# A change to a kernel

A Trainium2 kernel in raw Bass. Each change is traced through the code before it is run; then its result is given, and at the end why.

## The inputs

From the reference program:

~~~python
D_MODEL = 1024
BATCH = 1
SEQ = 1024
DEPTH = 1
EPS = 1e-6
POOL_WINDOWS = (2, 4, 8, 16)
POOL_GROUP = D_MODEL // 8
POOL_WIDTH = len(POOL_WINDOWS) * POOL_GROUP
DIL_PAIRS = ((128, 1), (512, 4), (2048, 16))
DIL_HEADS_PER_GROUP = 4
DIL_HEADS = len(DIL_PAIRS) * DIL_HEADS_PER_GROUP
DIL_HEAD_DIM = 64
DIL_QKV_WIDTH = DIL_HEADS * DIL_HEAD_DIM
DIL_OUT_WIDTH = DIL_HEADS_PER_GROUP * DIL_HEAD_DIM
REL_BUCKETS = 32
REL_MAX_DIST = 2048
SB_HEADS = 4
SB_HEAD_DIM = 128
SB_WIDTH = SB_HEADS * SB_HEAD_DIM
SB_BLOCK = 128
S5_WIDTH = D_MODEL // 2
S5_CH = 16
S5_GROUPS = S5_WIDTH // S5_CH
S5_STATE = 64
FFN_HIDDEN = ((8 * D_MODEL + 3 * 256 - 1) // (3 * 256)) * 256
N_BRANCHES = 4
IN_WIDTH = POOL_WIDTH + 3 * DIL_QKV_WIDTH + 3 * SB_WIDTH + S5_WIDTH
BRANCH_WIDTHS = (POOL_WIDTH, DIL_OUT_WIDTH, SB_WIDTH, S5_WIDTH)
BRANCH_WIDTH = sum(BRANCH_WIDTHS)
DN_HEAD_DIM = 128
DN_WIDTH = D_MODEL // 2
DN_HEADS = DN_WIDTH // DN_HEAD_DIM
SHORT_CONV = 4
GLA_VAL_DIM = 128
def setup_inputs(seed=0):
    out = dict(first_inputs(seed))
    for name, value in second_inputs(seed + 1).items():
        if name != "x":
            out[name + "_2"] = value
    return out
def setup_inputs(seed=0):
    import zlib
    import numpy as np
    out = dict(_drawn_inputs(seed))
    spreads = {}
    factors = {'pool_scale': 3.018,
     's5_a_re': 200.0,
     's5_a_im': 62.72,
     's5_log_dt': 64.0,
     's5_b_re': 64.0,
     's5_b_im': 64.0,
     's5_c_re': 64.0,
     's5_c_im': 64.0,
     'ffn_norm_g': 2.955}
    for name, (base, spread) in spreads.items():
        noise = np.random.default_rng([zlib.crc32(name.encode()), seed]).standard_normal(out[name].shape)
        drawn = base * np.exp(spread * noise) if base else spread * noise
        out[name] = jnp.asarray(drawn.astype(out[name].dtype))
    for name, factor in factors.items():
        out[name] = (out[name] * factor).astype(out[name].dtype)
    return out
~~~

## The kernel

This version passes the check below. Parts that the changes do not touch are left out, as marked.

~~~python
import math
import numpy as np
import concourse.bass as bass
from concourse import mybir
from concourse.alu_op_type import AluOpType as ALU
F32 = mybir.dt.float32
F32R = mybir.dt.float32r
I32 = mybir.dt.int32
ACT = mybir.ActivationFunctionType
AXX = mybir.AxisListType.X
T = 1024
NEG = -1.0e30
# ... lines 13 to 34 left out
def shape_constants():
    c = {}
    i = np.arange(128)
    c["ident"] = np.eye(128, dtype=np.float32)
# ... lines 39 to 42 left out
    lev = -((i[:, None] % 2 == 1) & (i[None, :] == i[:, None] - 1)).astype(np.float32)
    c["lev"] = np.concatenate([lev] + [(i[:, None] >> l == i[None, :] >> l).astype(np.float32) for l in range(1, 7)], 1)
# ... lines 45 to 48 left out
    for g, w in enumerate((2, 4, 8, 16)):
# ... lines 50 to 53 left out
    for g, d in enumerate(DILS):
# ... lines 55 to 140 left out
TB = 4 * T
SHARED = {
    "parts_hi": "xn_hi gx_hi ys5_hi yp_hi yd_hi ysb_hi mx_hi hn_hi f1_hi ln0_hi ox_hi ln1_hi f2_hi",
    "parts_lo": "xn_lo gx_lo ys5_lo yp_lo yd_lo ysb_lo mx_lo hn_lo f1_lo ln0_lo ox_lo ln1_lo f2_lo",
    "pe_sums": "x_ss f1_ss rfin_ss ln0_s ln0_ss ln1_s ln1_ss ln2_s ln2_ss ln2_total gn_ss unit_ss ada_mm bias_mm pool_mm G_mm",
    "pe_turned": "s5_ut s5_wt s5_yt yd_t dil_vT sb_vT abt_t tok kt_t gl_kT",
# ... lines 147 to 154 stand in the diff
    "ln_x": "ln0_x ln1_x ln2_x",
    "ln_dve": "ln0_c ln1_c ln2_c ln0_mu ln1_mu ln2_mu ln2_rest ln2_sum ln2_d ln2_var ln0_w ln0_add ln1_add ln2_add",
    "ln_m": "ln0_m ln1_m",
    "sums_x": "x2 f1_x x1 f2_x",
# ... lines 159 to 168 left out
    "sb_pe": "sb_s sb_e sb_o",
    "sb_act": "sb_q0 sb_q sb_v sb_l sb_hi sb_w sb_ones",
    "sb_dve": "sb_sp sb_acc sb_z sb_vt sb_k sb_mo",
    "proj_act": "sm raw2 conv_silu z_out v_raw gqk put",
# ... lines 173 to 179 stand in the diff
    "gla_pe": "gl_g gl_at gl_s gl_o",
    "gla_act": "gl_a gl_l gl_e gl_kdt gl_oc",
    "gla_dve": "gl_d gl_kd gl_att gl_S gl_z gn_z gn_d",
}
# ... lines 184 to 198 left out
    def give(self, kind, *which):
        return self.count(kind, which, 1)
# ... lines 201 to 205 left out
    def then_inc(self, *a):
        return self
    def activation(self, *a, **k):
        return self
# ... lines 210 to 225 left out
    def scalar_tensor_tensor(self, *a, **k):
        return self
    def tensor_copy(self, *a, **k):
        return self
    def tensor_reduce(self, *a, **k):
        return self
    def tensor_scalar(self, *a, **k):
        return self
    def tensor_tensor(self, *a, **k):
        return self
    def tensor_tensor_scan(self, *a, **k):
        return self
    def transpose(self, *a, **k):
        return self
# ... lines 240 to 242 left out
    def wait_ge(self, kind, *which):
        if (kind, which) == (self.own, (0,)):
            return
        name, value = self.signals.at(kind, which)
        if value > self.past.get(name, 0):
            self.e.wait_ge(self.signals.sems[name], value)
            self.past[name] = value
    def step(self):
        self.n += 1
        return self.signals.give(self.own, self.n)
# ... lines 253 to 273 left out
def build(nc, A, out, scr, spill, bsc, hid):
    from contextlib import ExitStack
    ctx = ExitStack()
    with ctx:
        sig = Signals(lambda kind: ctx.enter_context(nc.semaphore(kind)))
        give, land = sig.give, sig.land
        named = [0]
        def mem(name, addr, shape, dt=F32):
            named[0] += 1
            h = nc.alloc_sbuf_tensor_at(f"{name}_{named[0]}", list(shape), dt, offset=addr)
            return h[tuple(slice(None) for _ in shape)]
        def tile(name, addr, dt=F32):
            return mem(name, addr, [128, T], dt)
# ... lines 287 to 293 left out
        ident = mem("ident", base + 1728, [128, 128])
# ... lines 295 to 297 left out
        ones = mem("ones", base + 2752, [128, 128])
# ... lines 299 to 358 left out
        def half_steps(pe, i, ps, xs, hf, order=None, done=True, signal=None):
            s, kt = place(i), PLAN[i][3]
            pe.wait_ge("w_lo", i)
            for at, k in enumerate(order or range(kt)):
                hi, lo, ready = xs[k]
                pe.wait_ge(*ready[hf])
                for n, (w, x) in enumerate(((whis, hi), (whis, lo), (wlos, hi))):
# ... lines 366 to 369 left out
        def product_steps(pe, ring, name, ft, xs, *until, k0=0, order=None):
# ... lines 371 to 376 left out
            for at, k in enumerate(order or range(kt)):
                hi, lo, ready = xs[k]
                pe.wait_ge(*ready)
                for n, (w, x) in enumerate(((whis, hi), (whis, lo), (wlos, hi))):
# ... lines 381 to 389 left out
        def sum_over_partitions(pe, ps, x, first, last, *signal):
            for h in range(2):
                ins = pe.e.matmul(ps[:, h * 512:(h + 1) * 512], ones, x[:, h * 512:(h + 1) * 512], start=first, stop=last)
            if signal:
                ins.then_inc(*give(*signal))
        def transposed(pe, ps, src, n, *signal):
            for j in range(n):
                ins = pe.e.transpose(ps[:, j * 128:(j + 1) * 128], src[:, j * 128:(j + 1) * 128], ident)
            ins.then_inc(*give(*signal))
        def inverse_root(act, dst, src, n, signal, tables=True):
# ... lines 400 to 402 left out
            act.e.activation(dst, src, ACT.Ln, scale=1.0 / n, bias=epsc).then_inc(*give(signal[0] + "_ln", *signal[1:]))
            act.wait_ge(signal[0] + "_ln", *signal[1:])
            act.e.activation(dst, dst, ACT.Exp, scale=-0.5).then_inc(*give(*signal))
# ... lines 406 to 422 left out
        def input_sp(sp):
# ... lines 424 to 435 left out
            sp.e.dma_start(ident, A["c_ident"]).then_inc(*land("c_ident"))
# ... lines 437 to 442 left out
        def input_pe(pe):
            total = psum.take(pe, [2], "x_ss", ("xn_rstd_ln", 1))
            pe.wait_ge("c_ones")
            for k in range(8):
                pe.wait_ge("x_sq", k, 0)
                pe.e.matmul(total[:, half[0]], ones, xtmp[k % 3][:, half[0]], start=(k == 0), stop=(k == 7)).then_inc(*give("x_ss", k, 0))
# ... lines 449 to 451 left out
            for k in range(8):
                next(steps[0])
                next(steps[1])
                if 3 <= k < 7:
                    pe.wait_ge("x_add", k - 3)
                    pe.e.matmul(total[:, half[1]], ones, squared[2 * k - 6], start=(k == 3), stop=(k == 6)).then_inc(*give("x_ss", k - 3, 1))
            pe.wait_ge("c_hot")
            pe.wait_ge("c_relb")
            rows = psum.take(pe, [3], "bias", ("bias_row", 1))
# ... lines 461 to 495 left out
        def input_dve(dve):
            dve.e.memset(ones, 1.0).then_inc(*give("c_ones"))
# ... lines 498 to 520 left out
            for g in range(3):
                dve.wait_ge("bias_mm", g)
                dve.wait_ge("c_pen")
                rows = psum.of("bias")[0:4, 512 * g:512 * g + 384] if g < 2 else psum.of("bias2")[0:4, 0:384]
# ... lines 525 to 628 left out
        def s5_coefficients(dve):
# ... lines 630 to 635 left out
            for m in (1, 2, 4):
                a, o = slice(1, m + 1), slice(m + 1, 2 * m + 1)
                bro = lambda x: x[:, m:m + 1, :].to_broadcast([128, m, 16])
# ... lines 639 to 649 left out
            b3 = lambda x: x.unsqueeze(2).to_broadcast([128, 16, 16])
# ... lines 651 to 678 left out
        for hf in range(2):
            turned = [(f"ut{hf}{fl}{x}", 1) for fl in range(2) for x in range(2)]
            SLOTS += turned + [(f"wt{hf}{n}", 1) for n in range(2)] if hf else [(f"wt{hf}{n}", 1) for n in range(2)] + turned
            SLOTS += [(f"turn{hf}", 7), (f"sin{hf}", 7), (f"rot{hf}", 7)]
            SLOTS += [(f"y{hf}{fl}", 1) for fl in range(2)]
# ... lines 684 to 695 left out
        def beside_pe(pe):
            def stream():
                for p, (name, ft) in enumerate(BESIDE):
# ... lines 699 to 752 left out
        def s5_pe(pe):
# ... lines 754 to 757 left out
            for hf in range(2):
                pk = [psum.take(pe, (pA, pB)[gl], f"s5k{hf}{gl}", ("s5_ks", hf, gl)) for gl in range(2)]
                pe.wait_ge("s5_cl", hf)
                for n in range(8):
                    i = 8 * hf + n
                    for gl in range(2):
                        rows = slice(64 * gl, 64 * gl + 64)
                        for m, (w, x) in enumerate(((Br, CL[0]), (Bi, CL[1]))):
                            ins = pe.e.matmul(pk[gl][0:16, 128 * n:128 * n + 128], w[rows, i, :],
# ... lines 767 to 769 left out
            for hf in range(2):
                def turned_inputs():
                    for fl in range(2):
                        f = 2 * hf + fl
                        dst = work[3 + fl]
# ... lines 775 to 777 left out
                        for q in range(8):
                            ins = pe.e.transpose(ps[:, 128 * q:128 * q + 128], U[:, f, q::8], ident)
                        ins.then_inc(*give("s5_ut", f, 0))
                        beside(f"ut{hf}{fl}0")
# ... lines 782 to 784 left out
                        beside(f"ut{hf}{fl}1")
# ... lines 786 to 794 left out
                for n in range(2):
                    pe.wait_ge("s5_wT", hf, n)
                    for q in range(8):
                        for gl in range(2):
                            ins = pe.e.matmul(pbu[n][64 * gl:64 * gl + 64, 128 * q:128 * q + 128], WT[n][:, q, 64 * gl:64 * gl + 64],
                                              Ug[:, 2 * q + gl, :], start=True, stop=True)
# ... lines 801 to 803 left out
                for fl in range(2):
                    f = 2 * hf + fl
                    ps = psum.take(pe, (pA, pB)[fl], f"s5y{f}", ("s5_yc", f, 1))
                    pe.wait_ge("s5_h", hf, 1)
                    for j in range(4):
                        for gl in range(2):
                            rows = slice(64 * gl, 64 * gl + 64)
                            n = 4 * fl + j
# ... lines 812 to 826 left out
        def s5_act(act):
# ... lines 828 to 835 left out
            for hf in range(2):
                for gl in range(2):
                    act.wait_ge("s5_kmm", hf)
                    g = slice(16 * hf + gl, 16 * hf + 16, 2)
                    act.e.copy(Ks[:, g, :], psum.of(f"s5k{hf}{gl}")[0:16, :].rearrange("p (a b) -> p a b", a=8)).then_inc(*give("s5_ks", hf, gl))
# ... lines 841 to 846 left out
            for hf in range(2):
                def turned_inputs():
                    for fl in range(2):
# ... lines 850 to 857 left out
                        act.e.copy(Ug[:, 8 * fl:8 * fl + 8, :], v8(psum.of(f"s5ut{f}1"))).then_inc(*give("s5_ug", f))
# ... lines 859 to 872 left out
                for fl in range(2):
                    f = 2 * hf + fl
                    act.wait_ge("s5_h", hf, 1)
                    for gl in range(2):
                        act.wait_ge("s5_y", f)
                        act.e.copy(work[fl].rearrange("p (t j g c) -> p g t j c", t=8, j=4, g=2)[:, gl, :, :, :],
                                   psum.of(f"s5y{f}").rearrange("p (g j t c) -> p g t j c", g=2, j=4, t=8)[:, gl, :, :, :]).then_inc(*give("s5_yc", f, gl))
# ... lines 880 to 1341 left out
        def dil_pe(pe):
# ... lines 1343 to 1358 left out
            def values(g, blk):
# ... lines 1360 to 1363 left out
                for h in range(4):
                    pe.wait_ge("dil_e", u, h)
                    for k in range(W // 128):
                        c0 = 256 - W + 128 * k
# ... lines 1368 to 1465 left out
        def dil_dve(dve):
# ... lines 1467 to 1471 left out
            def scores(g, blk):
# ... lines 1473 to 1485 left out
                if g == 2:
                    dve.wait_ge("c_blk")
                    dve.e.tensor_tensor(S[:, :, cs], S[:, :, cs], blkm.unsqueeze(1).to_broadcast([128, 4, 128]), ALU.add).then_inc(*dve.step())
# ... lines 1489 to 1562 left out
        def combine_act(act):
            i = begin_act(act, "w_in", 22)
            for g in range(3):
                act.wait_ge("comb_e", g)
                act.e.activation(dE[:, g, :, :], dE[:, g, :, :], ACT.Exp).then_inc(*give("comb_x", g))
# ... lines 1568 to 1578 left out
        def combine_dve(dve, beside):
# ... lines 1580 to 1597 left out
            for g in range(3):
# ... lines 1599 to 1602 left out
                for h in range(4):
                    v = dR[:, g, :, 64 * h:64 * h + 64]
                    dve.e.tensor_tensor(v, v, dE[:, g, :, HN_[h]:HN_[h] + 1].to_broadcast([128, 8, 64]), ALU.mult).then_inc(*dve.step())
# ... lines 1606 to 1714 left out
        def sb_act(act):
            def scores(u):
# ... lines 1717 to 1723 left out
                act.e.activation(t1[:, cs], t1[:, cs], ACT.Exp, scale=-1.0).then_inc(*act.step())
                act.wait_ge(*act.last)
                act.e.activation(t1[:, cs], t1[:, cs], ACT.Ln, bias=1.0).then_inc(*give("sb_l", n))
# ... lines 1727 to 1731 left out
            def weights(u):
# ... lines 1733 to 1735 left out
                if u["first"]:
                    act.wait_ge(*last_e)
                    act.e.activation(t1[:, cs], z[:, cs], ACT.Exp).then_inc(*give("sb_w", n))
                else:
                    act.wait_ge("sb_z", n)
                    act.e.activation(t1[:, cs], t1[:, cs], ACT.Exp).then_inc(*give("sb_w", n))
# ... lines 1742 to 2395 left out
        def tap(act, v, i):
# ... lines 2397 to 2399 left out
            act.e.activation(GCB[v], GSG[v][:, FPAD:], ACT.Identity, scale=vec("fconv", 88 + ft), bias=vec("fconv_b", ft)).then_inc(*give("f2_tap", v, i))
        def ffn2_act(act):
            _, _, ga, ba = COMB[1]
# ... lines 2403 to 2408 left out
            for n, (i, v) in enumerate(plain):
# ... lines 2410 to 2445 left out
            for c, k0, n in PARTS:
                for ft in range(16 if c == LAST else 8):
                    if ft < 8:
                        begin_act(act, "w_down2", ft, k0)
                    if c == 0:
# ... lines 2451 to 2458 left out
                        act.e.activation(X1[:, ft, :], X1[:, ft, :], ACT.Identity, scale=ga[:, ft:ft + 1], bias=ba[:, ft:ft + 1]).then_inc(*give("res", ft))
# ... lines 2460 to 2463 left out
        def ffn2_dve(dve):
# ... lines 2465 to 2482 left out
            for n, (i, v) in enumerate(plain):
# ... lines 2484 to 2541 left out
        COMB = [[comb[:, 32 * n + 8 * j:32 * n + 8 * j + 8] for j in range(4)] for n in range(2)]
# ... lines 2543 to 2551 left out
        def comb_dve(dve):
            for n, (g, o, sc, sh) in enumerate((("ln0_g", "ln0_b", sc_a, sh_a), ("ln1_g", "ln1_b", sc_f, sh_f))):
                gs, bs, ga, ba = COMB[n]
# ... lines 2555 to 2560 left out
                dve.e.tensor_scalar(ba, vec(o, 0, 8), ALPHA, None, ALU.mult).then_inc(*give("cmb", n))
        def ln_sum_pe(pe, ln, hf, total, ready):
            ps = bank.take(pe, [6], f"{ln}_s{hf}", (f"{ln}_mu", hf))
            pe.wait_ge(*ready, hf)
            pe.e.matmul(ps, ones, total[:, half[hf]], start=True, stop=True).then_inc(*give(f"{ln}_s", hf))
        def ln_square(ln, k, hf):
            return ltmp[int(ln[2])][k % 4][:, half[hf if hf else k // 4]]
        def ln_square_pe(pe, ln, k, hf):
# ... lines 2569 to 2571 left out
            pe.e.matmul(bank.of(f"{ln}_ss{hf}"), ones, ln_square(ln, k, hf), start=(k == 0), stop=(k == 7)).then_inc(*give(f"{ln}_ss", k, hf))
        def ln_total_pe(pe, ln):
            ps = bank.take(pe, [7], f"{ln}_ss0", (f"{ln}_root_ln", 0))
            pe.wait_ge(f"{ln}_add", 7)
            pe.e.matmul(ps, ones, ln_square(ln, 0, 0), start=True, stop=True).then_inc(*give(f"{ln}_ss", 7, 0))
# ... lines 2577 to 2606 left out
        def ln_last_act(act, ln, k, hf, X):
            x = X[:, k, half[hf]]
            act.wait_ge(f"{ln}_x", k, hf)
            if ln == "ln2":
                act.e.activation(x, x, ACT.Identity, scale=vec("ln2_g", k), bias=vec("ln2_b", k)).then_inc(*give("xo", k, hf))
# ... lines 2612 to 2615 left out
            act.e.activation(modulated(k, hf), x, ACT.Identity, scale=gs[:, k:k + 1], bias=bs[:, k:k + 1]).then_inc(*give(f"{ln}_m", k, hf))
# ... lines 2617 to 2648 left out
        def ln0_sum_pe(pe, hf):
            ps = bank.take(pe, [7], f"ln0_s{hf}", ("ln0_mu", hf))
            pe.wait_ge("t1_sum", 7, hf)
            pe.e.matmul(ps, ones, tail_sum[hf], start=True, stop=True).then_inc(*give("ln0_s", hf))
        def ln0_rfin_pe(pe, hf):
            ps = bank.take(pe, [6], f"rfin{hf}", ("rfin_ln", hf))
            pe.wait_ge("t1_add", 7, hf)
            pe.e.matmul(ps, ones, tail_sq[:, half[hf]], start=True, stop=True).then_inc(*give("rfin_ss", hf))
        ln0_squares = L0[0][0:4] + between[9:13]
        def ln0_total_pe(pe):
            ps = bank.take(pe, [7], "ln0_ss0", ("ln0_w", 0))
            pe.wait_ge("ln0_add", 7)
            pe.e.matmul(ps, ones, ln0_squares[0], start=True, stop=True).then_inc(*give("ln0_ss", 7, 0))
# ... lines 2662 to 2665 left out
        def ln0_square_pe(pe, k, hf):
# ... lines 2667 to 2669 left out
            pe.e.matmul(bank.of(f"ln0_ss{hf}"), ones, L0[hf][k % 4], start=(k == 0), stop=(k == 7)).then_inc(*give("ln0_ss", k, hf))
# ... lines 2671 to 2683 left out
        def ln0_last_act(act, k, hf):
            gs, bs = COMB[0][0:2]
            t = L0[hf][k % 4]
            act.wait_ge("cmb", 0)
# ... lines 2688 to 2690 left out
            act.e.activation(t, X2[:, k, half[hf]], ACT.Identity, scale=gs[:, k:k + 1], bias=bs[:, k:k + 1]).then_inc(*give("ln0_m", k, hf))
# ... lines 2692 to 2779 left out
        m_addr = heap
        upper = mem("upper", y_at + 2 * TB, [128, 128])
        mS = mem("mS", y_at + 8704, [128, 128])
        mT = mem("mT", y_at + 9216, [128, 128])
# ... lines 2784 to 2793 stand in the diff
        wk = [tile("wk", wk_at + n * TB) for n in range(4)]
        VT = [mem("VT", heap + n * TB, [128, 8, 128]) for n in range(4)]
        O0 = PLAN.index(("w_o", 0, 0, 8))
        at_heap, at_ft, at_g, at_a = (lambda n: heap + n * TB), (lambda n: ft_at + n * TB), (lambda n: ft_at + (8 + n) * TB), y_at + TB
# ... lines 2798 to 2807 left out
        WK_AT = {u[0:2]: n for n, u in enumerate(WK_USES)}
# ... lines 2809 to 2814 left out
        def proj_dst(ft):
            h = ft % 4
            return FT[h][0] if ft < 4 else FT[h][1] if ft < 8 else work_tile("v", ft)
# ... lines 2818 to 2835 left out
        ST1_IN = {start + G_STEPS.index("st1"): hp for hp, start in enumerate(G_FROM)}
# ... lines 2837 to 2845 left out
        def gla_pe(pe, hp, step):
# ... lines 2847 to 2854 left out
            def states(c0, n, ring):
                ps = psum.take(pe, ring, f"gls{hp}{c0}", ("gl_S", hp, c0 + n - 1, 1))
                pe.wait_ge("gl_kdt", hp)
                pe.wait_ge("vt", 21 + 2 * hp)
                for c in range(c0, c0 + n):
                    r = slice(64 * (c % 2), 64 * (c % 2) + 64)
                    x = 512 * (c % 2) + 256 * ((c - c0) // 2)
                    ins = pe.e.matmul(ps[:, x:x + 256], kdt[hp][r, c // 2, :], vt[r, c // 2, :], start=True, stop=True)
                ins.then_inc(*give("gl_s", hp, c0))
            def outputs():
                pos = [psum.take(pe, ring, f"glo{hp}{hh}", ("gl_oc", hp, hh)) for hh, ring in enumerate(([3], dense))]
# ... lines 2866 to 2899 left out
            elif step == "root":
                for hh, ring in enumerate(([3], dense)):
# ... lines 2902 to 2905 left out
        def gla_act(act, hp, step):
            b, tA, tB = gb_[hp], gA[hp], gB[hp]
            if step == "gate":
# ... lines 2909 to 2912 left out
                act.e.activation(tA, psum.of(f"glg{hp}"), ACT.Identity, bias=vec("gla_bg", hp)).then_inc(*give("gl_a", hp))
# ... lines 2914 to 2916 left out
                act.e.activation(tB, tB, ACT.Exp, scale=-1.0).then_inc(*act.step())
                act.wait_ge(*act.last)
                act.e.activation(tB, tB, ACT.Ln, bias=1.0).then_inc(*give("gl_l", hp))
            elif step == "exp":
                act.e.preload_act_table_set("natural_log_exp_and_others")
                act.wait_ge("gl_d", hp)
                act.e.activation(tB, tB, ACT.Exp).then_inc(*give("gl_e", hp, 0))
                act.e.activation(tA, b, ACT.Exp).then_inc(*give("gl_e", hp, 1))
                act.wait_ge("gl_e", hp, 1)
                act.e.activation(b, b, ACT.Exp, scale=-1.0).then_inc(*give("gl_e", hp, 2))
                act.e.activation(gel[hp], gbl[hp], ACT.Exp).then_inc(*give("gl_e", hp, 3))
# ... lines 2928 to 2953 left out
        def gla_dve(dve, hp, step):
            b, tA, tB, bl = gb_[hp], gA[hp], gB[hp], gbl[hp]
            q, k, S = GQ[hp], GK[hp], GS[hp]
            def masked(hh):
                dve.wait_ge("gl_at", hp, hh)
                dve.wait_ge("c_mG")
                dve.e.tensor_tensor(gat[hp][:, hh, :, :], psum.of(f"gla{hp}{hh}").rearrange("p (a b) -> p a b", a=8),
                                    mG.unsqueeze(1).to_broadcast([128, 8, 128]), ALU.mult).then_inc(*give("gl_att", hp, hh))
            def states(c0, n):
                for c in range(c0, c0 + n):
                    dve.wait_ge("gl_s", hp, c0)
                    dve.wait_ge("gl_e", hp, 3)
                    dve.wait_ge("gl_z", hp) if c == 0 else dve.wait_ge("gl_S", hp, c - 1, 1)
                    for hh in range(2):
                        rows = slice(64 * hh, 64 * hh + 64)
                        x = 512 * (c % 2) + 256 * ((c - c0) // 2) + 128 * hh
                        dve.e.scalar_tensor_tensor(S[rows, c + 1, :], S[rows, c, :], gel[hp][rows, c:c + 1],
                                                   psum.of(f"gls{hp}{c0}")[rows, x:x + 128], ALU.mult, ALU.add).then_inc(*give("gl_S", hp, c, hh))
            if step == "sum":
# ... lines 2973 to 2983 left out
                dve.e.tensor_copy(bl.unsqueeze(2), b3[:, :, 63:64]).then_inc(*dve.step())
                dve.wait_ge(*dve.last)
                dve.e.tensor_tensor(tB.rearrange("p (c t) -> p c t", t=64), bl.unsqueeze(2).to_broadcast([128, 16, 64]), b3,
# ... lines 2987 to 3027 left out
        PARKED = [FT[0][0], FT[0][1], FT[1][0], FT[1][1], VT[0], VT[1]]
# ... lines 3029 to 3039 left out
        def proj_sp(sp):
            puts = iter(range(8))
            for slot, (kind, ft) in enumerate(PROJ):
                begin_sp(sp, "w_in2", ft)
                if slot == 0:
                    sp.wait_ge("ln0_lo", 7, 1)
                    sp.e.dma_start(g2, A["gate2"]).then_inc(*land("c_g2"))
                    for name, dst in (("upper", upper), ("mG", mG), ("mS", mS), ("mT", mT), ("lev", lev)):
# ... lines 3048 to 3080 left out
        def proj_pe(pe):
# ... lines 3082 to 3087 left out
            def gates():
                ps = psum.take(pe, dense, "abt", ("abt", 1))
# ... lines 3090 to 3092 left out
            def decays():
                ps = psum.take(pe, dense, "G", ("G", 1))
                pe.wait_ge("la")
                pe.wait_ge("c_upper")
                pe.e.matmul(ps[:, 0:32], upper, fl(la), start=True, stop=True).then_inc(*give("G_mm", 0))
                ps = psum.take(pe, dense, "gl", ("gl",), ("kl_sum",))
                pe.e.matmul(ps[:, 0:32], ones, fl(la), start=True, stop=True).then_inc(*give("G_mm", 1))
# ... lines 3100 to 3118 left out
            for slot, (kind, ft) in enumerate(PROJ):
# ... lines 3120 to 3144 left out
        def proj_act(act):
            later = []
            puts = iter(range(8))
            def put():
                _, _, ga, ba = COMB[0]
                k = next(puts, None)
                if k is not None:
                    act.wait_ge("ln0_lo", k, 1)
                    act.e.activation(X2[:, k, :], X2[:, k, :], ACT.Identity, scale=ga[:, k:k + 1], bias=ba[:, k:k + 1]).then_inc(*give("put", k))
# ... lines 3154 to 3160 left out
            def gates():
                act.wait_ge("abt", 1)
                act.e.activation(beta, abt[:, :, 4:8], ACT.Sigmoid).then_inc(*give("beta"))
                act.e.preload_act_table_set("natural_log_exp_and_others")
                act.e.activation(na, vec("alog", 0, 4), ACT.Exp).then_inc(*give("na"))
                act.wait_ge("la_raw")
                act.e.activation(t1_, la, ACT.Abs).then_inc(*act.step())
                act.wait_ge(*act.last)
                act.e.activation(t1_, t1_, ACT.Exp, scale=-1.0).then_inc(*act.step())
                act.wait_ge(*act.last)
                act.e.activation(t1_, t1_, ACT.Ln, bias=1.0).then_inc(*give("la_soft"))
                later.append(lambda: later.append(decays))
            def decays():
                act.e.preload_act_table_set("natural_log_exp_and_others")
                act.wait_ge("G_mm", 1)
                act.e.activation(fl(gl), psum.of("gl")[:, 0:32], ACT.Exp).then_inc(*give("gl"))
                act.wait_ge("kl_sum")
# ... lines 3178 to 3183 stand in the diff
                act.e.copy(work_tile("raw", ft), psum.of(i)).then_inc(*give("raw2", ft))
                projected(slot)
                act.wait_ge("conv", ft)
                act.e.activation(proj_dst(ft), proj_dst(ft), ACT.Silu).then_inc(*give("conv_silu", ft))
# ... lines 3188 to 3198 left out
            for slot, (kind, ft) in enumerate(PROJ):
# ... lines 3200 to 3234 left out
        def proj_dve(dve):
# ... lines 3236 to 3241 left out
            def gates():
                dve.wait_ge("abt_t")
                v = psum.of("abt").rearrange("p (a c) -> p a c", a=8)
                dve.e.tensor_copy(abt[:, :, 0:4], v[:, :, 0:4]).then_inc(*give("abt", 0))
                dve.e.tensor_copy(abt[:, :, 4:8], v[:, :, 32:36]).then_inc(*give("abt", 1))
                dve.wait_ge("abt", 1)
                dve.e.tensor_tensor(la, abt[:, :, 0:4], vec("dtb", 0, 4).unsqueeze(1).to_broadcast([128, 8, 4]), ALU.add).then_inc(*give("la_raw"))
                dve.wait_ge("la_soft")
                dve.e.scalar_tensor_tensor(la, la, 0.0, t1_, ALU.max, ALU.add).then_inc(*dve.step())
                dve.wait_ge("na")
# ... lines 3252 to 3257 stand in the diff
                dve.e.tensor_copy(fl(G), psum.of("G")[:, 0:32]).then_inc(*give("G", 0))
                dve.e.tensor_scalar(fl(nG), psum.of("G")[:, 0:32], -1.0, None, ALU.mult).then_inc(*give("G", 1))
                dve.wait_ge("gl")
                dve.wait_ge("G", 0)
# ... lines 3262 to 3267 stand in the diff
                w = [vec("conv", 12 * j + ft) for j in range(4)]
                if ft >= 8:
                    work_free(dve, "v", ft)
                elif ft % 4 >= 2:
# ... lines 3272 to 3283 left out
            def token(ft):
                dve.wait_ge("tok", ft)
                if ft < 16:
# ... lines 3287 to 3292 left out
                    dve.wait_ge("beta")
                    dve.e.tensor_tensor(VT[h], psum.of(f"tok{ft}").rearrange("p (a b) -> p a b", a=8),
                                        beta[:, :, h].unsqueeze(2).to_broadcast([128, 8, 128]), ALU.mult).then_inc(*give("vt", ft))
# ... lines 3296 to 3303 left out
            for slot, (kind, ft) in enumerate(PROJ):
# ... lines 3305 to 3320 left out
        Z, AT = (mem(n, area[a], [128, 8, 512]) for n, a in (("Z", 0), ("AT", 2)))
# ... lines 3322 to 3325 left out
        PREP = [[(2 * (b % 4) + x, 2 * (b // 4) + hh) for x in range(2) for hh in range(2)] for b in range(8)]
        LANES = ((0, 2), (4, 6), (1, 3), (5, 7))
        sl = [slice(128 * n, 128 * n + 128) for n in range(4)]
        v3 = lambda z: z.rearrange("p (n c) -> p n c", n=4)
# ... lines 3330 to 3332 left out
        i4 = by_pairs2(ident, 1).to_broadcast([128, 4, 32, 2, 2])
# ... lines 3334 to 3343 left out
        def inverse_at(b, l, wb):
            return Z[:, b, :] if l % 2 else wb[3]
        def prep_pe(pe, ring, b, wb):
            Mm, Tm, Yy, Ml = wb
            yield
            ps = bank.take(pe, ring, f"bg{b}", ("pp_ex", b))
            pe.wait_ge("pp_lb", b)
            for n in range(4):
                ins = pe.e.matmul(ps[:, sl[n]], Ml[:, sl[n]], upper, start=True, stop=True)
            ins.then_inc(*give("pp_bg", b))
            yield
            ba = bank.take(pe, ring, f"ba{b}", ("pp_m", b))
            bq = bank.take(pe, ring, f"bq{b}", ("pp_at", b))
            for n, (c, h) in enumerate(PREP[b]):
                cc = slice(128 * c, 128 * c + 128)
                kx, qx = FT[h][1], FT[h][0]
# ... lines 3360 to 3364 left out
                ka = pe.e.matmul(ba[:, sl[n]], kx[:, cc], kx[:, cc], start=True, stop=True)
                if n == 3:
                    ka.then_inc(*give("pp_a", b))
                kq = pe.e.matmul(bq[:, sl[n]], kx[:, cc], qx[:, cc], start=True, stop=True)
            kq.then_inc(*give("pp_q", b))
            yield
# ... lines 3371 to 3377 stand in the diff
                Zl = inverse_at(b, l, wb)
                even, odd = Zl[:, EVEN], Zl[:, ODD]
                Me = (Yy, Tm)[l % 2][:, PICKED]
                ps = bank.take(pe, ring, f"b1{b}{l}", ("pp_ye", b, l))
                pe.wait_ge("pp_z", b, l - 1)
# ... lines 3383 to 3385 left out
                for n in range(2):
                    ins = pe.e.matmul(ps[:, sl[n]], Me[:, sl[n]], odd[:, sl[n]], start=True, stop=True)
                ins.then_inc(*give("pp_y", b, l))
                ps = bank.take(pe, ring, f"b3{b}{l}", ("pp_tm", b, l))
                for n in range(2):
                    ins = pe.e.transpose(ps[:, sl[n]], even[:, sl[n]], ident)
                ins.then_inc(*give("pp_zT", b, l))
                yield
                ps = bank.take(pe, ring, f"b2{b}{l}", ("pp_z", b, l))
                pe.wait_ge("pp_ye", b, l)
                pe.wait_ge("pp_tm", b, l)
                for n in range(2):
                    ins = pe.e.matmul(ps[:, sl[n]], Tm[:, sl[n]], Yy[:, sl[n]], start=True, stop=True)
                ins.then_inc(*give("pp_tx", b, l))
                yield
# ... lines 3401 to 3411 stand in the diff
            yield
            yield
            yield
            for l in range(1, 7):
                act.wait_ge("pp_zT", b, l)
# ... lines 3417 to 3422 stand in the diff
        def prep_pool(pool, b, wb):
            Mm, Tm, Yy, Ml = wb
            def picked(l):
                pool.wait_ge("pp_at", b)
                if l > 2:
                    pool.wait_ge("pp_y", b, l - 2)
                pool.e.tensor_copy((Yy, Tm)[l % 2][:, PICKED].rearrange("p (q s) -> p q s", s=1 << l), even_blocks(Mm, l)).then_inc(*give("pp_mc", b, l))
# ... lines 3430 to 3440 left out
        def prep_dve(dve, b, wb, before):
            Mm, Tm, Yy, Ml = wb
            ATb = AT[:, b, :]
            if before is None:
                dve.wait_ge("prod", O0 - 1)
            else:
# ... lines 3447 to 3455 stand in the diff
            dve.wait_ge("c_mS")
            dve.e.scalar_tensor_tensor(v3(Tm), v3(bg), -1.0, mS.unsqueeze(1).to_broadcast([128, 4, 128]), ALU.mult, ALU.add).then_inc(*give("pp_d", b, 0))
            dve.wait_ge("c_mT")
# ... lines 3459 to 3485 stand in the diff
                dve.wait_ge("pp_at", b)
                dve.wait_ge("pp_y", b, l)
                dve.e.tensor_tensor(v2(Yy[:, EVEN]), v2(bank.of(f"b1{b}{l}")[:, EVEN]), m, ALU.mult).then_inc(*give("pp_ye", b, l))
# ... lines 3489 to 3494 stand in the diff
        KT2 = [mem("KT", at_heap(4 + h), [128, 8, 128]) for h in range(4)]
        small = [mem("small", y_at + n * TB // 8, [128, 128]) for n in range(16)] + [mem("small", at_g(0) + n * TB // 8, [128, 128]) for n in range(4)]
        OD = wk
        St_ = [[small[2 * h], small[2 * h + 1]] for h in range(4)]
# ... lines 3499 to 3504 left out
        def group(c, h):
            return 4 * (h // 2) + c // 2, sl[2 * (c % 2) + h % 2]
        def delta_sp(sp):
# ... lines 3508 to 3510 left out
            for n in range(4):
                sp.wait_ge("pp_z", (2, 6)[n // 2], 6)
# ... lines 3513 to 3515 left out
            for n in range(4):
                sp.wait_ge("pp_z", (3, 7)[n // 2], 6)
# ... lines 3518 to 3522 left out
        def norm_pe(pe, ring, f, hf):
            ps = bank.take(pe, ring, f"gn{f}{hf}", ("gn_root_ln", f, hf))
            pe.wait_ge("gn_sq", f, hf)
            pe.e.matmul(ps, ones, nrm[f][hf], start=True, stop=True).then_inc(*give("gn_ss", f, hf))
# ... lines 3527 to 3553 left out
        def chunk_pe(pe):
            rc = [banks[4 + h] for h in range(4)]
            for c in range(8):
                if c:
# ... lines 3558 to 3563 stand in the diff
                yield
                for h in range(4):
                    b, s = group(c, h)
                    pe.wait_ge("pp_ec", b, 6)
                    if c:
                        pe.wait_ge("rd", c, h)
                    else:
# ... lines 3571 to 3575 left out
                        pe.wait_ge("pp_z", b, 6)
                    pe.e.matmul(rc[h][:, 128:256], Z[:, b, s], rb_[h] if c else VT[h][:, 0, :], start=(c == 0), stop=True,
                                skip_group_check=True).then_inc(*give("rc_v", c, h))
                yield
                for h in range(4):
                    b, s = group(c, h)
# ... lines 3582 to 3603 left out
        def chunk_dve(dve):
            for c in range(8):
                if c:
                    for h in range(4):
# ... lines 3608 to 3613 left out
                        dve.wait_ge("eG")
                        dve.e.scalar_tensor_tensor(rb_[h], banks[4 + h][:, 0:128], eG[:, c, h:h + 1], VT[h][:, c, :],
# ... lines 3616 to 3618 left out
                if c < 7:
                    for h in range(4):
# ... lines 3621 to 3624 left out
                        else:
                            dve.wait_ge("S", c, h)
                            dve.wait_ge("gl")
                            dve.e.scalar_tensor_tensor(Sn, St_[h][c % 2], gl[:, c, h:h + 1], p3, ALU.mult, ALU.add).then_inc(*give("S", c + 1, h))
# ... lines 3629 to 3638 left out
        def delta_pe(pe):
# ... lines 3640 to 3642 left out
            def rest(s):
                if s in KT_AT:
# ... lines 3645 to 3649 left out
                    for x in range(2):
                        ps = bank.take(pe, ring, f"kt{h}{x}", ("kt", h, x))
                        for n in range(4):
                            ins = pe.e.transpose(ps[:, sl[n]], FT[h][1][:, chunk(4 * x + n)], ident)
# ... lines 3654 to 3706 left out
        def delta_dve(dve):
            def rest(s):
                if s in KT_AT:
                    h = KT_AT[s]
                    for x in range(2):
                        dve.wait_ge("kt_t", h, x)
                        dve.wait_ge("kl")
                        dve.wait_ge("away7", "lo")
                        dve.wait_ge("away10", "hi")
                        dve.e.tensor_tensor(KT2[h][:, 4 * x:4 * x + 4, :], v3(bank.of(f"kt{h}{x}")),
                                            kl[:, 4 * x:4 * x + 4, h].unsqueeze(2).to_broadcast([128, 4, 128]), ALU.mult).then_inc(*give("kt", h, x))
# ... lines 3718 to 3727 left out
            lanes = [prep_dve(dve, LANES[n][0], WB[n], None) for n in range(4)]
            then = [prep_dve(dve, LANES[n][1], WB[n], LANES[n][0]) for n in range(4)]
# ... lines 3730 to 3857 left out
        def ln2_pe(pe):
# ... lines 3859 to 3861 left out
            pe.e.matmul(s, ones, rest, start=True, stop=False).then_inc(*give("ln2_total", 0))
            pe.wait_ge("ln2_c", 7, 1)
            pe.e.matmul(s, ones, X1[:, 7, half[1]], start=False, stop=True).then_inc(*give("ln2_s", 2))
            ss = bank.take(pe, [7], "ln2_ss1", ("ln2_var",))
            pe.wait_ge("ln2_sum", 6)
            pe.e.matmul(ss, ones, total, start=True, stop=False).then_inc(*give("ln2_total", 1))
            pe.wait_ge("ln2_sq", 7, 1)
            pe.e.matmul(ss, ones, ln2_square(7), start=False, stop=True).then_inc(*give("ln2_ss", 7, 1))
# ... lines 3870 to 3992 left out
def layouts(i):
# ... lines 3994 to 4005 left out
    for b, n in enumerate((512, 256, 512, 512)):
# ... lines 4007 to 4054 left out
~~~

## The check

Each version is built for the chip and then run in the instruction-level simulator with its race detector on. The run must end, and the outputs must be finite and agree with the reference within bounds. A version can fail by a data race, a semaphore race, a deadlock, NaN or inf, wrong values, a read of memory that it has not written, or a refusal by the build. The simulator fills memory that was never written with NaN and refuses most reads of bytes that still belong to an earlier tile.

## Change 1, to the kernel above

~~~diff
--- before.py
+++ after.py
@@ -147,8 +147,8 @@
     "act_roots": "xn_rstd_ln xn_rstd f1_root_ln f1_root rfin_ln rfin ln0_root_ln ln0_root ln1_root_ln ln1_root ln2_root_ln ln2_root "
                  "gn_root_ln gn_root unit_root_ln unit_root",
     "act_squares": "x_sq sq t1_sq ln0_sq ln1_sq ln2_sq ln2_mu_sq gn_sq unit_sq",
-    "act_gates": "beta na la_soft gl kl eG_exp",
-    "dve_gates": "abt la_raw la G kl_sum eG cmb",
+    "act_gates": "beta na la_soft gl kl eG_exp ln_beta",
+    "dve_gates": "abt la_raw la G kl_sum eG cmb beta_floor Gb",
     "s5_act": "s5_ua s5_ug s5_wT s5_ks s5_sin s5_yc s5_u",
     "s5_dve": "s5_w s5_cl s5_turn s5_rot s5_h s5_hz s5_yu",
     "s5_pe": "s5_kmm s5_bu s5_y",
@@ -173,7 +173,7 @@
     "proj_dve": "conv unit vt",
     "prep_pe": "pp_bg pp_a pp_q pp_t pp_y pp_zT pp_tx",
     "prep_act": "pp_ex pp_e1 pp_e2 pp_tm pp_ec",
-    "prep_dve": "pp_ye pp_lb pp_d pp_m pp_at pp_l pp_z",
+    "prep_dve": "pp_ye pp_lb pp_d pp_m pp_at pp_l pp_z pp_qx",
     "chunk_pe": "rc_k rc_v rc_s rc_o",
     "chunk_act": "vn od",
     "chunk_dve": "kt rd S",
@@ -2784,10 +2784,12 @@
         lev = mem("lev", y_at + 9728, [128, 896])
         abt = mem("abt", y_at + 13312, [128, 8, 8])
         beta, la, t1_, gl, G, nG, eG, kl = (mem("g", y_at + 13568 + 128 * n, [128, 8, 4]) for n in range(8))
+        Gb = t1_
         na = mem("na", y_at + 14592, [128, 4])
         fl = lambda z: z.rearrange("p a b -> p (a b)")
         ft_at = y_at + 14656
         FT = [[tile("FT", ft_at + (2 * h + n) * TB) for n in range(2)] for h in range(4)]
+        FQ = mem("FQ", ft_at, [128, 4, 2, T])
         mG = mem("mG", ft_at + 10 * TB, [128, 128])
         g2 = mem("g2", ft_at + 10 * TB + 512, [128, 256])
         wk_at = ft_at + 10 * TB + 1536
@@ -3178,6 +3180,8 @@
                 act.e.activation(fl(kl), fl(kl), ACT.Exp).then_inc(*give("kl"))
                 act.wait_ge("G", 0)
                 act.e.activation(fl(eG), fl(G), ACT.Exp).then_inc(*give("eG_exp"))
+                act.wait_ge("beta_floor")
+                act.e.activation(fl(Gb), fl(Gb), ACT.Ln).then_inc(*give("ln_beta"))
             def conv(i, ft):
                 work_free(act, "raw", ft)
                 act.wait_ge("prod", i)
@@ -3252,6 +3256,8 @@
                 dve.e.tensor_scalar(na, na, -1.0, None, ALU.mult).then_inc(*dve.step())
                 dve.wait_ge(*dve.last)
                 dve.e.tensor_tensor(la, la, na.unsqueeze(1).to_broadcast([128, 8, 4]), ALU.mult).then_inc(*give("la"))
+                dve.wait_ge("beta")
+                dve.e.tensor_scalar(Gb, beta, 1e-36, None, ALU.max).then_inc(*give("beta_floor"))
                 later.append(lambda: later.append(decays))
             def decays():
                 dve.wait_ge("G_mm", 0)
@@ -3262,6 +3268,8 @@
                 dve.e.tensor_tensor(fl(kl), psum.of("gl")[:, 0:32], fl(G), ALU.subtract).then_inc(*give("kl_sum"))
                 dve.wait_ge("eG_exp")
                 dve.e.scalar_tensor_tensor(fl(eG), fl(eG), -1.0, fl(beta), ALU.mult, ALU.mult).then_inc(*give("eG"))
+                dve.wait_ge("ln_beta")
+                dve.e.tensor_tensor(fl(Gb), fl(Gb), fl(G), ALU.add).then_inc(*give("Gb"))
             def conv(ft):
                 projected()
                 r, dst = work_tile("raw", ft), proj_dst(ft)
@@ -3371,7 +3379,7 @@
             ps = bank.take(pe, ring, f"bt{b}", ("pp_z", b, 0))
             pe.wait_ge("pp_l", b, 0)
             for n in range(4):
-                ins = pe.e.transpose(ps[:, sl[n]], Ml[:, sl[n]], ident)
+                ins = pe.e.transpose(ps[:, sl[n]], Z[:, b, sl[n]], ident)
             ins.then_inc(*give("pp_t", b))
             yield
             for l in range(1, 7):
@@ -3401,11 +3409,12 @@
         def prep_act(act, b, wb):
             Mm, Tm, Yy, Ml = wb
             yield
+            act.wait_ge("pp_d", b, 0)
+            for n, (c, h) in enumerate(PREP[b]):
+                act.wait_ge("Gb")
+                act.e.activation(Tm[:, sl[n]], Tm[:, sl[n]], ACT.Exp, bias=Gb[:, c, h:h + 1]).then_inc(*give("pp_e1", b, n))
             act.wait_ge("pp_d", b, 1)
             act.e.activation(Ml, bank.of(f"bg{b}"), ACT.Exp).then_inc(*give("pp_ex", b))
-            for n, (c, h) in enumerate(PREP[b]):
-                act.wait_ge("G", 0)
-                act.e.activation(Tm[:, sl[n]], Tm[:, sl[n]], ACT.Exp, bias=G[:, c, h:h + 1]).then_inc(*give("pp_e1", b, n))
             for n, (c, h) in enumerate(PREP[b]):
                 act.wait_ge("G", 1)
                 act.e.activation(Yy[:, sl[n]], Yy[:, sl[n]], ACT.Exp, bias=nG[:, c, h:h + 1]).then_inc(*give("pp_e2", b, n))
@@ -3417,6 +3426,8 @@
                 act.wait_ge("pp_tx", b, l - 1) if l > 1 else act.wait_ge("pp_m", b)
                 act.e.copy(Tm[:, EVEN], bank.of(f"b3{b}{l}")[:, EVEN]).then_inc(*give("pp_tm", b, l))
                 act.wait_ge("pp_z", b, l - 1)
+                if l == 1:
+                    act.wait_ge("pp_qx", b)
                 act.e.copy(next_place(inverse_at(b, l + 1, wb), l, 0), runs(inverse_at(b, l, wb)[:, EVEN], l)).then_inc(*give("pp_ec", b, l))
                 yield
                 yield
@@ -3447,9 +3458,9 @@
                 dve.wait_ge("pp_z", before, 6)
                 dve.wait_ge("pp_ec", before, 6)
             dve.wait_ge("la")
-            for n, (c, h) in enumerate(PREP[b]):
-                ins = dve.e.tensor_scalar(Ml[:, sl[n]], ones, la[:, c, h:h + 1], None, ALU.mult)
-                ins.then_inc(*(give("pp_lb", b) if n == 3 else dve.step()))
+            c0, h0 = PREP[b][0]
+            dve.e.tensor_copy(Ml.rearrange("p (x h c) -> p x h c", x=2, h=2),
+                              la[:, c0:c0 + 2, h0:h0 + 2].unsqueeze(3).to_broadcast([128, 2, 2, 128])).then_inc(*give("pp_lb", b))
             yield
             bg = bank.of(f"bg{b}")
             dve.wait_ge("pp_bg", b)
@@ -3459,27 +3470,24 @@
             dve.e.tensor_tensor(v3(Yy), v3(bg), mT.unsqueeze(1).to_broadcast([128, 4, 128]), ALU.add).then_inc(*give("pp_d", b, 1))
             yield
             ba, bq = bank.of(f"ba{b}"), bank.of(f"bq{b}")
-            for n, (c, h) in enumerate(PREP[b]):
-                dve.wait_ge("pp_a", b)
-                dve.wait_ge("pp_e1", b, 3)
-                ins = dve.e.scalar_tensor_tensor(Mm[:, sl[n]], ba[:, sl[n]], beta[:, c, h:h + 1], Tm[:, sl[n]], ALU.mult, ALU.mult)
-                ins.then_inc(*(give("pp_m", b) if n == 3 else dve.step()))
+            dve.wait_ge("pp_a", b)
+            dve.wait_ge("pp_e1", b, 3)
+            dve.e.tensor_tensor(Mm, ba, Tm, ALU.mult).then_inc(*give("pp_m", b))
+            dve.wait_ge("pp_m", b)
+            dve.wait_ge("c_lev")
+            dve.e.tensor_tensor(v3(Z[:, b, :]), v3(Mm), lev[:, 0:128].unsqueeze(1).to_broadcast([128, 4, 128]), ALU.mult).then_inc(*give("pp_l", b, 0))
             dve.wait_ge("pp_q", b)
             dve.wait_ge("pp_e2", b, 3)
             dve.e.tensor_tensor(ATb, bq, Yy, ALU.mult).then_inc(*give("pp_at", b))
-            for n, (c, h) in enumerate(PREP[b]):
-                qx = FT[h][0][:, 128 * c:128 * c + 128]
-                dve.wait_ge("pp_ex", b)
-                dve.e.tensor_tensor(qx, qx, Ml[:, sl[n]], ALU.mult).then_inc(*dve.step())
-            dve.wait_ge(*dve.last)
-            dve.wait_ge("pp_m", b)
-            dve.wait_ge("c_lev")
-            dve.e.tensor_tensor(v3(Ml), v3(Mm), lev[:, 0:128].unsqueeze(1).to_broadcast([128, 4, 128]), ALU.mult).then_inc(*give("pp_l", b, 0))
             yield
             dve.wait_ge("pp_t", b)
             for w, part in enumerate((EVEN, ODD)):
                 ins = dve.e.tensor_tensor(by_pairs(Z[:, b, part], 4), by_pairs2(bank.of(f"bt{b}"), 4)[:, :, :, w, :], i4[:, :, :, w, :], ALU.add)
                 ins.then_inc(*(give("pp_z", b, 0) if w else dve.step()))
+            dve.wait_ge("pp_ex", b)
+            dve.wait_ge("pp_at", b)
+            qx = FQ[:, h0:h0 + 2, 0, 128 * c0:128 * c0 + 256].rearrange("p h (x c) -> p x h c", x=2)
+            dve.e.tensor_tensor(qx, qx, Ml.rearrange("p (x h c) -> p x h c", x=2, h=2), ALU.mult).then_inc(*give("pp_qx", b))
             yield
             for l in range(1, 7):
                 m = lev[:, 128 * l:128 * l + 128].unsqueeze(1).to_broadcast([128, 2, 128])
@@ -3489,6 +3497,8 @@
                 yield
                 dve.wait_ge("pp_tx", b, l)
                 dve.wait_ge("pp_z", b, l - 1)
+                if l == 1:
+                    dve.wait_ge("pp_qx", b)
                 dve.e.tensor_tensor(next_place(inverse_at(b, l + 1, wb), l, 1), runs(inverse_at(b, l, wb)[:, ODD], l), runs(bank.of(f"b2{b}{l}")[:, EVEN], l),
                                     ALU.subtract).then_inc(*give("pp_z", b, l))
                 yield
@@ -3558,6 +3568,7 @@
                     for h in range(4):
                         pe.wait_ge("S", c, h)
                         pe.wait_ge("od", c - 1, h)
+                        pe.wait_ge("pp_qx", group(c, h)[0])
                         pe.e.matmul(rc[h][:, 0:128], FT[h][1][:, chunk(c)], St_[h][c % 2], start=True, stop=True, skip_group_check=True)
                         pe.e.matmul(rc[h][:, 384:512], St_[h][c % 2], FT[h][0][:, chunk(c)], start=False, stop=False,
                                     skip_group_check=True).then_inc(*give("rc_k", c, h))
~~~

### Trace

1. The hunks in diff order:
 - `SHARED` gains `ln_beta` (act_gates), `beta_floor` and `Gb` (dve_gates), and `pp_qx` (prep_dve).
 - `Gb = t1_` is an alias. `FQ` [128,4,2,T] is laid over the eight `FT` tiles.
 - ACT `decays` adds a Ln on `Gb`. DVE `gates` adds the floor of `beta` into `Gb`. DVE `decays` adds `G`.
 - PE transposes `Z[:, b, sl[n]]` in place of `Ml`.
 - ACT does the four `Tm` exponentials first, with bias `Gb`, and then `Ml = exp(bg)`. At l=1 it waits for `pp_qx`.
 - DVE fills `Ml` by one copy, forms `Mm` by one product, writes the level-0 term to `Z`, and scales q after `pp_z` 0 through `FQ`. At l=1 it waits for `pp_qx`.
 - `chunk_pe` waits for `pp_qx` before the state matmuls.

2. New semaphore kinds. ACT gives `beta`, `na`, `la_soft`, ... `ln_beta`, so act_gates still has one incrementing engine. DVE gives `beta_floor`, `Gb` and `pp_qx`, as it gives everything else printed under those two shared names. Counts therefore rise in one queue's order, and the Trainium skill states that the ScalarE and VectorE queues are strict FIFO. No second engine can meet one of these waits.

3. Does writing `Gb` destroy a `t1_` still needed? The last printed reader is DVE's `scalar_tensor_tensor(la, la, 0.0, t1_, ALU.max, ALU.add)`. After it come the `na` step, `dve.wait_ge(*dve.last)`, and the `la` product. That wait is on a later step of the same counter, so the read of `t1_` has finished before the floor writes. The ACT write of `t1_` was covered by `la_soft`. The floor reads `beta` after `dve.wait_ge("beta")`. The region is y_at+13824 to y_at+13952; the first sixteen `small` tiles end at y_at+8192, the other four start at `at_g(0)`, above the region, and `lev` ends at y_at+13312, so none touches it.

4. Can the gates wait on each other in a ring? DVE gives `beta_floor` in `gates`, before its `decays` is queued. ACT `decays` gives `gl`, `kl` and `eG_exp`, then waits for `beta_floor` and gives `ln_beta`. DVE `decays` gives `kl_sum`, waits for `eG_exp`, gives `eG`, then waits for `ln_beta`. ACT never waits for `eG` or `Gb` here, so the order runs straight through. `G` is covered by the earlier `dve.wait_ge("G", 0)`.

5. Values of `Gb`. The floor 1e-36 keeps Ln finite, about -82.9 at worst. exp(-bg + mS + G + ln beta) equals beta·exp(-bg + mS + G), with `beta` and `G` both per partition at the same `[:, c, h]`. The masked `NEG` entries still give 0. The factor beta has moved from the DVE product into the exponential, so `Mm = ba * Tm` is the same quantity. The product has one PSUM and one SBUF input, which is legal.

6. The copy into `Ml`. For b=0, c0=0 and h0=0; for b=5, c0=2 and h0=2; for b=7, c0=6 and h0=2. `PREP` runs x outer and hh inner, so n = 2x+hh, which is the `(x h c)` split of 512 into 2·2·128. `la[:, c0:c0+2, h0:h0+2]` with a trailing step-0 dimension has shape [128,2,2,128]. Every column block receives its own (c,h), and the three free dimensions suit the engine.

7. ACT order around `bg`. ACT waits for `pp_d` 0, after which DVE has finished writing `Tm`. DVE may still be reading `bg` for `Yy` while ACT exponentiates `Tm`, but ACT touches only SBUF there. `pp_d` 1 stands before ACT reads `bg`, so the two engines never meet in that PSUM bank. `Ml` was read by PE for `pp_bg`, which DVE awaited before `pp_d`. The bank is still freed by `pp_ex`, and nothing ACT newly waits for before it needs PE to take that bank again.

8. `Z` as the level-0 place. DVE gives `pp_m`, waits for it, waits for `c_lev`, and writes `Z[:, b, :]` with `pp_l`. PE waits for `pp_l` and reads `Z`. DVE waits for `pp_t` before overwriting the EVEN and ODD parts. Read-after-write and write-after-read are both closed. Could the earlier write hit an older user of area[0]? The first lanes wait for `prod` of O0-1, then for `pp_a` and `pp_e1`, so PE and ACT have passed their earlier work. What area[0] held is in omitted lines; the printed waits leave no visible reader.

9. Life of `Ml`. It holds exp(bg) from `pp_ex`. Its next writers are the level-1 outputs, since `inverse_at(b, 2, wb)` is `wb[3]`. ACT writes one half after `wait_ge("pp_qx", b)` at l=1, and DVE the other after the same wait. Pool's `picked` writes only `Yy` and `Tm`. The fill for the next block of the same lane waits for `pp_z` 6 and `pp_ec` 6 of `before`, both later than `pp_qx`.

10. The q scaling. `FQ[:, h, 0, :]` begins at ft_at+2h·4096, exactly `FT[h][0]`. For b=5 the view takes heads 2 and 3, columns 256 to 511, arranged as [128, x, h, 128] to match `Ml`. PE's `kq` needs the unscaled q: DVE waited for `pp_q` before `pp_at`, so those matmuls are complete. The bytes were written through the `FT` handles at the same addresses. Does the span across `FT[h][1]` collide with PE reading k? The access steps over those bytes. The existing ACT and DVE halves of `next_place` also interleave without a wait between them.

11. Removed waits. The loop over q formerly preceded `pp_l`, so anything after `pp_z` 0 saw scaled q. Who reads it now? `chunk_pe` reads `FT[h][0][:, chunk(c)]` only under `if c`, and it waits for `pp_qx` of `group(c, h)[0]`. For c=1, h=0 that is b=0; for c=4, h=3, b=6; for c=7, h=2, b=7. These match `PREP`. Chunk 0 has no such read in the printed lines.

12. Could that PE wait block PE's own prep? `pp_qx` needs `pp_t`, `pp_ex` and `pp_at`. One yield later the same chunk needs `pp_z` b 6, six levels beyond `pp_t`. The interleaving is in omitted lines, but that later wait requires `prep_pe` to be nearly finished by then. ACT's and DVE's l=1 waits depend only on work already placed before them. No cycle follows.

13. Pool's `picked` at l=1 writes `Tm` after `pp_at`. DVE's read of `Tm` for `Mm` and the level-0 read of `Mm` both precede `pp_at` in the DVE queue. Pool therefore starts after them.

14. Forecast: no step leaves a fault standing. The riskiest new access is the late in-place scaling of q from `Ml`. It is closed on the writer side by the two `wait_ge("pp_qx", b)` lines at l=1, and on the reader side by `pe.wait_ge("pp_qx", group(c, h)[0])`. The residual risk is in the omitted interleaving and the earlier tenant of `Z`. A pass is expected.

Verdict before the run: it passes the check (chance of passing: 87 in 100).

### Result

The version read memory that it had not written, or went out of bounds.

~~~text
RuntimeError: Attempt to read data for sbuf tensor FQ_280_328 (id: 285) accessed memory that's potentially conflicting with
  - FT_272_320 (line 283, 
~~~

## Trying a fix

The message says that a read through `FQ` (name counter 280, id 285) touched bytes of `FT_272_320`; it breaks off after "line 283,". The eight `FT` tiles are allocated directly before `FQ`, so they count 272 to 279 and 272 is `FT[0][0]`. Projection wrote q through `FT`; the change's `qx = FQ[...]` then reads it through a second tensor that never wrote those bytes. Equal addresses, noted in step 10, do not give the new handle ownership. Writing through `FQ` would likely make the later `FT[h][0]` read in `chunk_pe` fail likewise. The repair must read and write each head through its own `FT` handle. Two products of two chunks each do that, keep the late scaling and `pp_qx`, and spare every other `FT` user. `FQ` has no other printed use, and `Gb` shares the handle of `t1_`.

~~~diff
--- before.py
+++ after.py
@@ -2790,5 +2790,4 @@
         ft_at = y_at + 14656
         FT = [[tile("FT", ft_at + (2 * h + n) * TB) for n in range(2)] for h in range(4)]
-        FQ = mem("FQ", ft_at, [128, 4, 2, T])
         mG = mem("mG", ft_at + 10 * TB, [128, 128])
         g2 = mem("g2", ft_at + 10 * TB + 512, [128, 256])
@@ -3487,6 +3486,8 @@
             dve.wait_ge("pp_ex", b)
             dve.wait_ge("pp_at", b)
-            qx = FQ[:, h0:h0 + 2, 0, 128 * c0:128 * c0 + 256].rearrange("p h (x c) -> p x h c", x=2)
-            dve.e.tensor_tensor(qx, qx, Ml.rearrange("p (x h c) -> p x h c", x=2, h=2), ALU.mult).then_inc(*give("pp_qx", b))
+            for hh in range(2):
+                qx = FT[h0 + hh][0][:, 128 * c0:128 * c0 + 256].rearrange("p (x c) -> p x c", x=2)
+                ins = dve.e.tensor_tensor(qx, qx, Ml.rearrange("p (x h c) -> p x h c", x=2, h=2)[:, :, hh, :], ALU.mult)
+                ins.then_inc(*(give("pp_qx", b) if hh else dve.step()))
             yield
             for l in range(1, 7):
~~~

Each product now touches only the tile that projection wrote, and `chunk_pe` reads it through that same handle. Blocks n = 2x+hh of `Ml` still meet chunk c0+x and head h0+hh. The second product gives `pp_qx` after the first in the same queue, the pattern that the `pp_z` 0 pair already uses. No space is added. The remaining risk is a fault that this refusal hid, most likely the earlier write to `Z` or the unseen interleaving. Chance of passing: 86 in 100.

The patched version passed the check.

The run confirms that reading and writing q through `FT[h][0]` ends the refusal and that no second fault shows; it was not run on a chip. The bytes and values are as before, so only the check is quieted, at the price of one product over both heads becoming two. "Each product now touches only the tile that projection wrote" is too narrow: each also reads `Ml`. "The repair must read and write each head through its own `FT` handle" is too strict: one allocation, with the `FT` tiles taken as views of it, would also give writer and reader the same tensor.

## Why change 1 failed

The simulator refuses most reads, under another name, of bytes that still belong to an earlier tile. The rule comes from the message and the stated check. Before the change each q product went through `FT[h][0]`, the handle that `proj_dst` gives for the writing, so ownership never came into question.

On a chip the address is the same: `FQ[:, h, 0, :]` starts 2h·4096 bytes past `ft_at`, exactly `FT[h][0]`, and stays within one partition's row. The waits on `pp_q`, `pp_at`, `pp_ex` and `pp_qx` order the accesses, so only the checker objects; this was not run on a chip.

The trace in hindsight. Step 10 went wrong. It took the read to be good because "The bytes were written through the `FT` handles at the same addresses". That fact was the warning: `mem` makes a new tensor at each call, so `FQ` had no writer under its own name before the product read it.

The same step answered correctly, by the stride, whether the span over `FT[h][1]` collides ("The access steps over those bytes"); its further remark on `next_place` is unrelated and adds nothing. Step 1 correctly called `Gb = t1_` an alias, and the contrast with a second allocation was visible in the same hunk.

Step 14 named the right access as riskiest but closed it only with semaphores. The patched version keeps those waits and changes the handle, and it passes.

Step 12 misnamed a wait: as printed, `pe.wait_ge("pp_z", b, 6)` is indented below the `else` of `if c`, while the chunks that wait for `pp_qx` have c above 0. The wait printed for every chunk is `pe.wait_ge("pp_ec", b, 6)`, which is also far beyond `pp_t`. The interleaving is in left-out lines, but the patched version ran to its end with the same waits, so no cycle showed.

To carry over. When a change adds an allocation over the address of existing tiles, check for its first read whether the bytes were written under that allocation's name; matching addresses and complete waits do not satisfy this simulator, whereas access through the handle that wrote the bytes, with the same waits, does.
